# A change to a kernel

A Trainium2 kernel in raw Bass. Each change is traced through the code before it is run; then its result is given, and at the end why.

## The inputs

From the reference program:

~~~python
D_MODEL = 1024
BATCH = 1
SEQ = 512
DEPTH = 1
D_MIX = D_MODEL
D_A = D_MIX // 2
D_B = D_MIX - D_A
N_HEADS_A = 8
HEAD_DIM_A = D_A // N_HEADS_A
N_GROUPS_B = 8
GROUP_DIM_B = D_B // N_GROUPS_B
CHUNK = 128
CONV_WIDTH = 31
D_IN = 2 * D_A + 2 * D_B
D_FF = -(-8 * D_MODEL // (3 * 256)) * 256
N_MOD = 6
EPS = 1e-6
DEPTH_2 = 2
HEAD_DIM = 64
FOX_HEADS = 8
NSA_HEADS = 8
NSA_KV_GROUPS = 2
NSA_GROUP_SIZE = NSA_HEADS // NSA_KV_GROUPS
CMP_BLOCK = 32
CMP_STRIDE = 16
SLC_BLOCK = 64
N_SELECT = 16
WINDOW = 512
Q_BLOCK = 128
POOL_WINDOWS = (2, 4, 8, 16)
POOL_GROUP = D_MODEL // len(POOL_WINDOWS)
FFN_HIDDEN = -(-8 * D_MODEL // (3 * 256)) * 256
RMS_EPS = 1e-6
NEG_INF = -1e30
BIG = 1e30
N_EVEN = (DEPTH_2 + 1) // 2
N_ODD = DEPTH_2 // 2
MIX_WIDTH = (FOX_HEADS + NSA_HEADS) * HEAD_DIM
KV_DIM = NSA_KV_GROUPS * HEAD_DIM
IN_COLS = sum(IN_SIZES)
_drawn_inputs = setup_inputs
def setup_inputs(seed=0):
    out = dict(first_inputs(seed))
    for name, value in second_inputs(seed + 1).items():
        if name != "x":
            out[name + "_2"] = value
    return out
def setup_inputs(seed=0):
    import zlib
    import numpy as np
    out = dict(_drawn_inputs(seed))
    spreads = {}
    factors = {'b_in': 4.644, 'a_ln_g': 4.483, 'a_ln_b': 8.0, 'b_conv_b': 4.27, 'b_gn_b': 6.684}
    for name, (base, spread) in spreads.items():
        noise = np.random.default_rng([zlib.crc32(name.encode()), seed]).standard_normal(out[name].shape)
        drawn = base * np.exp(spread * noise) if base else spread * noise
        out[name] = __import__('jax').numpy.asarray(drawn.astype(out[name].dtype))
    for name, factor in factors.items():
        out[name] = (out[name] * factor).astype(out[name].dtype)
    return out
~~~

## The kernel

This version passes the check below. Parts that the changes do not touch are left out, as marked.

~~~python
from contextlib import ExitStack
import numpy as np
import concourse.bass as bass
from concourse import mybir
F32 = mybir.dt.float32
F32R = mybir.dt.float32r
ALU = mybir.AluOpType
ACT = mybir.ActivationFunctionType
P = 128
S = 512
D = 1024
C = D // P
# ... lines 13 to 18 left out
FF = 2816
CF = FF // P
KH = CF // 2
NH = 8
DH = 64
NCMP = (S // 16) - 1
CMPB = 32
# ... lines 26 to 34 left out
COL = {}
_at = 0
for _n, _w in _SIZES:
    COL[_n] = _at
    _at += _w
NVEC = _at
ADA_N = 8
# ... lines 42 to 48 left out
ROUND, N0, O0 = {}, {}, {}
LAG = 3
_r, _b, _o = R_P1 + 4, 16, 2 + 16
for _n in ("w_out", "ffi0", "ffo0", "att5", "att6", "att_out", "ffi1", "ffo1", "pool", "ffi2", "ffo2"):
    ROUND[_n], N0[_n], O0[_n] = _r, _b, _o
# ... lines 54 to 56 left out
def build_program(nc, xT, vec, ada_w, w_in, w_out, ffi, ffo, ln_rows, ws, bs, att_w, att_out, bf, pe, w1, w2,
                  pool_w, f2i, f2o, outT):
    ctx = ExitStack()
    with ctx:
        def sb(name, shape, dt=F32):
            return ctx.enter_context(nc.sbuf_tensor(name, shape, dt))
        def sem(name):
            return ctx.enter_context(nc.semaphore(name))
        RAW = [sb(f"raw{i}", [P, KH * P]) for i in range(4)]
        WH = [sb(f"w_hi{i}", [P, KH * P], F32R) for i in range(2)]
        WL = [sb(f"w_lo{i}", [P, KH * P], F32R) for i in range(2)]
        X = sb("x_res", [P, C, S])
# ... lines 69 to 71 left out
        HH = sb("h_hi", [P, C, S], F32R)
        with ExitStack() as sub:
            HS = sub.enter_context(nc.sbuf_tensor("h_scratch", [P, C, S], F32))
        HL = sb("h_lo", [P, C, S], F32R)
        TMP = sb("tmp", [P, 2, S])
        TMP2 = sb("tmp2", [P, 2, S])
        IDN = sb("ident", [P, P])
        VEC = sb("vec_sb", [P, NVEC])
        MOD = sb("mod", [P, 64])
        GS = sb("gs", [P, 3, C])
        PG = sb("pool_gs", [P, C])
        CACT = sb("c_act", [P, C])
        ONE = sb("ones", [P, P])
        STAT = sb("stat", [P, 16])
        NHALF = sb("nhalf", [P, 4])
        SEL4 = sb("row_group", [P, 4])
        AE = [RAW[3][:, D:D + 2 * P], RAW[2][:, D:D + 2 * P]] + [HS[:, 0, 2 * P * i:2 * P * i + 2 * P] for i in range(2)]
        ACC = TMP2[:, 0, :]
        DG = TMP2[:, 1, :]
        LX, LA, LE = TMP[0:NH, 0, :], TMP[0:NH, 1, :], TMP2[0:NH, 0, :]
        RQ0 = DG
        PS = [ctx.enter_context(nc.psum_tensor(f"bank{i}", [P, S], F32)) for i in range(2)]
        QB = ctx.enter_context(nc.psum_tensor("bank23", [P, 2, S], F32))
        TB = ctx.enter_context(nc.psum_tensor("bank45", [P, 2, S], F32))
# ... lines 96 to 102 stand in the diff
            U = lb("u_act", [P, CA, S])
            V = lb("v_act", [P, CA, S])
            Y = lb("y_pad", [P, CA, S + TAPS])
# ... lines 106 to 124 left out
        with ExitStack() as life:
            def lb2(name, shape, dt=F32):
                return life.enter_context(nc.sbuf_tensor(name, shape, dt))
            with ExitStack() as sub:
                W1B = sub.enter_context(nc.sbuf_tensor("w1b", [P, 2, CMPB, DH], F32))
            AH = lb2("ao_hi", [P, C, S], F32R)
            AL = lb2("ao_lo", [P, C, S], F32R)
            with ExitStack() as sub:
# ... lines 133 to 139 stand in the diff
            KS = lb2("k_slc", [P, S])
            KW = lb2("k_win", [P, S])
            VF = lb2("vf", [P, S])
# ... lines 143 to 145 left out
            SELB = lb2("c_selector", [P, NH, P], F32R)
# ... lines 147 to 150 left out
            MSK = lb2("mask", [P, S])
# ... lines 152 to 161 left out
            ALB = lb2("alibi", [P, 2, S])
# ... lines 163 to 166 left out
        with ExitStack() as life:
            def lb3(name, shape, dt=F32):
                return life.enter_context(nc.sbuf_tensor(name, shape, dt))
            FH = lb3("hid_hi", [P, CF, S], F32R)
            FL = lb3("hid_lo", [P, CF, S], F32R)
            M = lb3("m_out", [P, C, S])
            RQ = M[:, 0, :]
            SXM, SMM = HS[:, 6, :], HS[:, 7, :]
# ... lines 175 to 180 stand in the diff
        ev = [sem(f"bank{i}_evacuated") for i in range(2)]
        raw_used = sem("raw_block_used")
        ld_ada = [sem(f"ada_block_loaded{i}") for i in range(4)]
# ... lines 184 to 191 left out
        const_ready, pool_chain, c_ready, mod_ready = (sem(n) for n in (
# ... lines 193 to 206 left out
        n_lo = sem("normed_chunk_lo")
        n_xm = sem("x_times_m")
        n_xms = sem("x_times_m_summed")
        n_mms = sem("m_squares_summed")
        n_st = sem("next_mean_square_steps")
# ... lines 212 to 217 stand in the diff
                self.sq, self.used, self.acc, self.t, self.hi, self.lo = at
                self.acc_end = at[2] + n_acc_
        kinds = (("n1", C, 1, C - 1, C, C, C), ("nb", CA, 1, CA - 1, CA, CA, CA), ("na", CA, 1, CA - 1, CA, CA, CA),
                 ("n2", C, 1, C, C, C, C), ("nf", C, 1, C, C, 0, 0), ("q0", 0, 1, 0, 0, C, C),
                 ("r1", C, 1, C, C, 0, 0), ("q1", 0, 1, 0, 0, C, C), ("r2", C, 1, C, C, 0, 0),
                 ("q2", 0, 1, 0, 0, 0, 0), ("r3", C, 1, C, C, 0, 0), ("q3", 0, 1, 0, 0, C, C),
                 ("r4", C, 1, C, C, 0, 0))
        nj, at = {}, [0] * 6
# ... lines 226 to 240 stand in the diff
                with eng.Fori(0, n) as g:
                    body(g, False)
            if not uniform:
                body(count - 1, True)
        def follow(name):
            return {"w_out": (C, ROUND["ffi0"]), "ffi0": (KH, ROUND["ffo0"]), "ffo0": (C, ROUND["att5"]),
                    "att5": (C, ROUND["att6"]), "att6": (C, ROUND["att_out"]), "att_out": (C, ROUND["ffi1"]),
# ... lines 248 to 250 left out
        def is_last(name, g, t):
            return isinstance(g, int) and g == G[name] - 1 and t == 3
        def last_split(name, step):
            kc, rnd = follow(name)
            step(N0[name] + 4 * G[name] + 1, 1, 1, kc, rnd)
        def phase_splits(name, eng, step, evac, hold=False):
            kc, nxt = kc_of(name), follow(name)
            uniform = nxt is not None and nxt[0] == kc and not hold
            def body(g, last):
                for t in range(4):
                    n = N0[name] + 4 * g + t
                    if t < 2:
                        step(n + 2, t % 2, t + 2, kc, ROUND[name] + g)
                    elif not last:
                        step(n + 2, t % 2, t - 2, kc, ROUND[name] + g + 1)
                    elif nxt is not None and not (hold and t == 3):
# ... lines 267 to 276 stand in the diff
            for k in range(kc):
                if ready is not None:
                    pe_.wait_ge(n_lo, ready + k + 1)
                w_h, w_l = WH[par][:, k * P:(k + 1) * P], WL[par][:, k * P:(k + 1) * P]
                pe_.matmul(bank[:, :], w_h, hi[:, k0 + k, :], start=start and k == 0, stop=False)
                pe_.matmul(bank[:, :], w_h, lo[:, k0 + k, :], start=False, stop=False)
                last = pe_.matmul(bank[:, :], w_l, hi[:, k0 + k, :], start=False, stop=stop and k == kc - 1)
                if between is not None and k < kc - 1:
                    between(k)
            last.then_inc(mm, 1)
        def pe_phase(name, hi, lo, ready, behind_first):
            def up(g, t, lows=None):
                nc.tensor.wait_ge(ev[t % 2], O0[name] // 2 + 2 * g + t // 2)
# ... lines 290 to 297 left out
        def pe_phase_renewed(name, q):
            pe_, n = nc.tensor, N0[name]
            def part(t, k):
                w_h, w_l = WH[t][:, k * P:(k + 1) * P], WL[t][:, k * P:(k + 1) * P]
# ... lines 302 to 329 left out
        def pe_down(name, hid_ready, behind_first=None):
            def down(g, t):
                if t % 2 == 0:
                    nc.tensor.wait_ge(ev[t // 2], O0[name] // 2 + g)
# ... lines 334 to 344 left out
        def pe_sum(nj_):
            nc.tensor.wait_ge(n_acc, nj_.acc_end)
# ... lines 347 to 357 stand in the diff
                                     stop=i == TC - 1, skip_group_check=True)
            m.then_inc(n_used, 1)
        def pe_bcast(nj_, bank=None):
            nc.tensor.wait_ge(n_dg, nj_.turn)
            nc.tensor.matmul((RB if bank is None else bank)[:, :], ONE[:, :], DG, start=True, stop=True).then_inc(n_rb, 1)
        def pe_sum_cross(nj_, js):
            if js == 0:
                nc.tensor.wait_ge(coef, 4)
                nc.tensor.matmul(NS[:, 12:13], ONE[:, :], CACT[:, 0:1], start=True, stop=True)
            nc.tensor.wait_ge(n_xms, 9 * js + 9)
            nc.tensor.wait_ge(n_mms, 9 * js + 9)
            for a, acc in enumerate((SXM, SMM)):
                for i in range(TC):
                    m = nc.tensor.matmul(NS[:, 4 + 4 * a + i:5 + 4 * a + i], acc[:, i * P:(i + 1) * P], ONE[:, 0:1],
                                         start=True, stop=True)
            m.then_inc(n_used, 1)
        def pe_bcast_next(nj_):
            nc.tensor.wait_ge(n_dg, nj_.turn)
            nc.tensor.matmul(RB2[:, :], ONE[:, :], DG, start=True, stop=True).then_inc(n_rb, 1)
# ... lines 377 to 379 left out
        def dve_diag(nj_, width, mean=True):
# ... lines 381 to 426 left out
        def act_parts(nj_, K, k0=0, shift=None, behind=None):
            for k in range(K):
# ... lines 429 to 431 left out
                else:
                    nc.scalar.activation(HH[:, k0 + k, :], TMP[:, k % 2, :], ACT.Identity,
                                         bias=shift(k)).then_inc(n_hi, 1)
                if behind is not None:
                    behind(k)
        def dve_parts(nj_, K, src, gain, k0=0, shift=None, bank=None, between=None, before_low=None):
            nc.vector.wait_ge(n_rb, nj_.turn)
            def low(k):
# ... lines 440 to 462 left out
        def dve_gated(nj_, name, m, b, gate0, last=False, crossed=False):
            cnt = O0[name] // 2
            nc.vector.wait_ge(mm, m[1])
            nc.vector.scalar_tensor_tensor(X[:, bass.ds(m[0], 1), :], PS[b][:, :].rearrange("p (a s) -> p a s", a=1),
                                           MOD[:, bass.ds(gate0 + m[0], 1)], X[:, bass.ds(m[0], 1), :],
                                           ALU.mult, ALU.add).then_inc(ev[b], 1)
            if last:
                return
            nc.vector.wait_ge(n_sq, nj_.sq + m[0] + 1)
            nc.vector.wait_ge(n_acc, nj_.acc + m[0] + 1)
            nc.vector.tensor_tensor(ACC, ACC, TMP[:, b, :], ALU.add).then_inc(n_acc, 1)
            if crossed:
                dve_with_shift(m[0])
                dve_with_gain(m[0], b)
        def dve_with_shift(m):
            nc.vector.wait_ge(n_xms, m + 1)
            nc.vector.scalar_tensor_tensor(SXM.rearrange("p (a s) -> p a s", a=1), X[:, bass.ds(m, 1), :],
                                           GS[:, 1, bass.ds(m, 1)], SXM.rearrange("p (a s) -> p a s", a=1),
                                           ALU.mult, ALU.add).then_inc(n_xms, 1)
        def dve_with_gain(m, b):
            nc.vector.wait_ge(n_sg, m + 1)
            nc.vector.wait_ge(n_mms, m + 1)
            nc.vector.tensor_tensor(SMM, SMM, TMM[:, b, :], ALU.add).then_inc(n_mms, 1)
        def act_gated(nj_, name, m, b, half, gain=None):
            nc.scalar.wait_ge(ev[b], O0[name] // 2 + half + 1)
            nc.scalar.activation(TMP[:, b:b + 1, :], X[:, bass.ds(m, 1), :], ACT.Square).then_inc(n_sq, 1)
            if gain is not None:
                nc.scalar.activation(TMM[:, b:b + 1, :], X[:, bass.ds(m, 1), :], ACT.Square,
                                     scale=GS[:, gain, bass.ds(m, 1)]).then_inc(n_sg, 1)
# ... lines 492 to 645 left out
        def _(sp):
            sp.dma_start(VEC[:, :], vec).then_inc(ld_vec, 16)
            def load(s, src, width):
                sp.dma_start(RAW[s][:, 0:width], src).then_inc(ld[s], 16)
# ... lines 650 to 679 left out
            for n in range(12):
# ... lines 681 to 686 left out
                if n == 9:
                    sp.dma_start(LNR[:, :, :], ln_rows.rearrange("(o a) n -> o a n", o=1).to_broadcast([P, 2, DA])).then_inc(ld_ln, 16)
                    sp.dma_start(WS[:, :, :], ws).then_inc(ld_ws, 16)
# ... lines 690 to 692 left out
            for t in range(4):
                sp.wait_ge(wlo, 13 + t)
                load(t, w_out[t], C * P)
                ada_loads(sum(ADA_STEPS[:12 + t]) + 4)
            for t in range(4):
                sp.wait_ge(wlo, N0["w_out"] + t + 1)
                load(t, w_out[4 + t], C * P)
                ada_loads(min(sum(ADA_STEPS[:17 + t]) + 4, ADA_B))
            def stream(name, src, width, base=0, first=0):
                with sp.Fori(first, G[name]) as g:
                    for s in range(4):
                        sp.wait_ge(wlo, N0[name] + 4 * g + s - 3)
# ... lines 705 to 712 stand in the diff
            for s in range(4):
                sp.wait_ge(wlo, N0["ffi2"] - 3 + s)
                load(s, pool_w[s], 4 * P)
            for s in range(4):
                sp.wait_ge(raw_used, ADA_A + s + 1)
                load(s, f2i[44 + s], C * P)
            stream("ffi2", f2i, C * P, base=44, first=1)
            stream("ffo2", f2o, KH * P, base=16)
            for k in range(C):
                sp.wait_ge(xs[4], k + 1)
                sp.dma_start(outT[:, k, :], X[:, k, :]).then_inc(store_done, 16)
            sp.wait_ge(store_done, 16 * C)
        @blk.gpsimd
        def _(pool):
# ... lines 727 to 779 left out
            pool.wait_ge(n_lo, nj["n2"].lo + C)
# ... lines 781 to 785 left out
            for i in range(ADA_C):
# ... lines 787 to 793 left out
                if i + 2 < ADA_C:
                    pool.wait_ge(late_used, i + 1)
# ... lines 796 to 801 stand in the diff
            chain(pool.memset(W2B[:, :, :], 0.0))
            for h in range(2):
# ... lines 804 to 806 left out
            chain(pool.iota(DM[:, :], pattern=[[1, S]], base=-(S - P), channel_multiplier=-1,
# ... lines 808 to 812 left out
            chain(pool.affine_select(out=DC[:, :, :], in_=DC[:, :, :], compare_op=ALU.is_ge, fill=NEG,
                                     base=-(CMPB - 1), pattern=[[P, TC], [-16, NCMP]], channel_multiplier=1))
            chain(pool.memset(CM[:, :, :], 1.0))
            chain(pool.affine_select(out=CM[:, :, :], in_=CM[:, :, :], compare_op=ALU.is_ge, fill=0.0,
                                     base=-(CMPB - 1), pattern=[[P, TC], [-16, NCMP]], channel_multiplier=1))
# ... lines 818 to 850 left out
        def _(pe_):
# ... lines 852 to 858 left out
            def ada_rows(j, sem_, count):
                pe_.wait_ge(sem_, count)
                acc = AAC[:, j % 2, :] if j < ADA_N - 2 else LACC[:, j - ADA_N + 2, :]
                bank = PS[4] if j == ADA_N - 1 else PS[5]
# ... lines 863 to 877 left out
            def first_two(n, bank_count, order, ready, at=None):
                def part(t, k, e):
                    w_h, w_l = WH[t][:, k * P:(k + 1) * P], WL[t][:, k * P:(k + 1) * P]
                    pe_.matmul(PS[t][:, :], w_h, HH[:, k, :], start=e == 0, stop=False)
                    pe_.matmul(PS[t][:, :], w_h, HL[:, k, :], start=False, stop=False)
                    return pe_.matmul(PS[t][:, :], w_l, HH[:, k, :], start=False, stop=e == C - 1)
                for step in range(C + LAG):
                    if step >= LAG:
                        if step == LAG:
                            pe_.wait_ge(ev[1], bank_count)
                            pe_.wait_ge(wlo, n + 2)
                        m = part(1, order[step - LAG], step - LAG)
                    if at is not None:
                        at(step)
                    if step < C:
                        if step == 0:
                            pe_.wait_ge(ev[0], bank_count)
                            pe_.wait_ge(wlo, n + 1)
                        pe_.wait_ge(n_lo, ready + step + 1)
                        m0 = part(0, order[step], step)
                        if step == C - 1:
                            m0.then_inc(mm, 1)
                m.then_inc(mm, 1)
# ... lines 901 to 999 left out
            for n in range(2, C):
                pe_.wait_ge(ev[n % 2], O0["w_out"] // 2 + n // 2)
# ... lines 1002 to 1006 left out
            pe_sum_last(nj["n2"])
            pe_bcast(nj["n2"])
            ada_rows(5, ada_used, C * 4)
            pe_phase("ffi0", HH, HL, nj["n2"].lo, lambda: ada_turn(5))
            ada_rows(6, late_used, C)
            ada_rows(7, late_used, 2 * C)
            def last_turns():
# ... lines 1014 to 1035 stand in the diff
                    m = pe_.transpose(bank[:, i * P:(i + 1) * P], src[:, i * P:(i + 1) * P], IDN[:, :])
                m.then_inc(done, 1)
            pe_.wait_ge(ld_att, 16 * 4)
            for kv in range(2):
                pe_.wait_ge(a5["ke"], kv + 1)
# ... lines 1041 to 1050 left out
            def lin_step(name, j, k, first=None, last=None):
                t, n = j % 2, N0[name] + j
                hi, lo = (AH, AL) if name == "att_out" else (HH, HL)
                if first is None:
                    first, last = k == 0, k == C - 1
# ... lines 1056 to 1058 left out
                w_h, w_l = WH[t][:, k * P:(k + 1) * P], WL[t][:, k * P:(k + 1) * P]
# ... lines 1060 to 1091 left out
            def qk(it, x):
                kind, i = PAIRS[x]
                par = it % 2
# ... lines 1095 to 1108 left out
                else:
                    L = (i + 1) * P
# ... lines 1111 to 1139 left out
            def pv(it, x):
# ... lines 1141 to 1147 left out
                bank = PS[6] if kind == "fox" else PS[7]
# ... lines 1149 to 1218 left out
            def pool_windows(g):
                pe_.wait_ge(p10["window"], g + 1)
                pe_.wait_ge(p10["zt"], TC * (g + 1))
                for mo in range(2):
                    pe_.wait_ge(ev[mo], O0["pool"] // 2 + g)
                    for i in range(TC):
                        n = P + (2 ** (g + 1) - 1 if i < TC - 1 else 0)
                        m = pe_.matmul(PS[mo][:, i * P:i * P + n], ZT[:, i, 256 * g + P * mo:256 * g + P * mo + P],
                                       PA[:, 0 if i == 0 else 1, g, 0:n], start=i == 0, stop=i == TC - 1,
                                       skip_group_check=True)
# ... lines 1229 to 1242 left out
        def _(act):
# ... lines 1244 to 1250 left out
            def group_silu(c):
                act.wait_ge(j1["gx"], c + 1)
                act.activation(CV[:, c, :], CV[:, c, :], ACT.Silu, bias=vcol("gn_b", c),
                               scale=vcol("gn_g", c)).then_inc(j1["yb"], 1)
# ... lines 1255 to 1291 left out
            for n in range(16):
# ... lines 1293 to 1306 left out
                elif n < 12:
                    if n == 8:
                        act.wait_ge(j1["y"], CA)
                    act.activation(V[:, n - 8, :], PS[b][:, :], ACT.Gelu, bias=vcol("b_in", n)).then_inc(ev[b], 1)
                else:
                    act.activation(U[:, n - 12, :], PS[b][:, :], ACT.Gelu, bias=vcol("b_in", n)).then_inc(ev[b], 1)
                if n in (8, 14):
                    ada_flatten(2 + n // 14)
            def last_square(k):
                if k == 1:
                    act.wait_ge(j1["ya"], CA)
                    act.activation(sq_p1(3), YA[:, 3, :], ACT.Square).then_inc(n_sq, 1)
# ... lines 1319 to 1321 left out
            phase_splits("w_out", act, act_step,
                         lambda g, t: act_gated(nj["n2"], "w_out", 4 * g + t, t % 2, 2 * g + t // 2), hold=True)
            last_split("w_out", act_step)
            act_parts(nj["n2"], C, shift=lambda k: MOD[:, 24 + k:25 + k])
            ada_flatten(5)
# ... lines 1327 to 1345 stand in the diff
                    act.activation(LE, LA, ACT.Exp, scale=-1.0).then_inc(a5["ex"], 1)
                    act.wait_ge(a5["ex"], 1)
                    act.activation(LA, LE, ACT.Ln, bias=1.0).then_inc(a5["lnx"], 1)
                elif (g, t) == (1, 2):
                    act.wait_ge(a5["vt"], 1)
                    act.activation(VST[:, :, :], PS[4][:, :].rearrange("p (a b) -> p a b", a=TC), ACT.Copy).then_inc(a5["vtc"], 1)
                elif (g, t) == (1, 3):
                    for kv in range(2):
                        act.wait_ge(a5["hc"], kv + 1)
                        for h in range(2):
                            q = slice(64 * h, 64 * h + NCMP)
                            ins = act.activation(G0[q, kv, :], PS[2 + kv][q, 0:DH], ACT.Gelu_apprx_tanh)
# ... lines 1358 to 1364 stand in the diff
                    for kv in range(2):
                        act.wait_ge(a5["g1t"], kv + 1)
                        act.activation(G1[:, kv, :], PS[2 + kv][:, 128:128 + NCMP], ACT.Copy).then_inc(a5["g1"], 1)
                elif sl == 6:
                    for kv in range(2):
                        act.wait_ge(a5["kc2"], kv + 1)
                        act.activation(KCF[:, kv, :], PS[2 + kv][:, 256:256 + NCMP], ACT.Copy).then_inc(a5["kcf"], 1)
                elif sl == 9:
                    act.wait_ge(a5["vct"], 1)
                    act.activation(VCT[:, :], PS[2][0:NCMP, 384:384 + P], ACT.Copy).then_inc(a5["vctc"], 1)
                    act.wait_ge(a5["vt"], 2)
                    act.activation(VWT[:, :, :], PS[5][:, :].rearrange("p (a b) -> p a b", a=TC), ACT.Copy).then_inc(a5["vtc"], 1)
# ... lines 1377 to 1388 left out
            def exp(it, x):
# ... lines 1390 to 1396 left out
                else:
                    L = (i + 1) * P
# ... lines 1399 to 1443 left out
            for g in range(4):
                act.wait_ge(ld[g], 16 * (ROUND["pool"] + 1))
                for k in range(2):
                    ins = act.activation(PWG[:, g, 256 * k:256 * k + 256], RAW[g][:, 256 * k:256 * k + 256], ACT.Copy,
                                         scale=vcol("norm_g2", 32 + 2 * g + k))
# ... lines 1449 to 1451 left out
            def pool_scaled(g):
                act.wait_ge(n_rs, nj["q2"].count)
                for i in range(TC):
                    act.wait_ge(p10["z"], 2 * g + i // 2 + 1)
                    act.activation(ZT[:, i, 256 * g:256 * g + 256],
                                   PS[2 + 2 * (g % 2) + i // 2][:, 256 * (i % 2):256 * (i % 2) + 256], ACT.Copy,
                                   scale=STAT[:, 12 + i:13 + i]).then_inc(p10["zt"], 1)
            def pool_squares(o):
# ... lines 1460 to 1465 left out
                act.activation(ACC if o == 0 else TMP[:, b, :], PS[b][:, :], ACT.Square,
                               scale=vcol("pool_s", o)).then_inc(n_sq, 1)
# ... lines 1468 to 1470 left out
                act.activation(SMM if o == 0 else TMM[:, b, :], PS[b][:, :], ACT.Square,
                               scale=PG[:, o:o + 1]).then_inc(ev[b], 1)
# ... lines 1473 to 1482 left out
        def _(dve):
# ... lines 1484 to 1642 left out
            gain(1, 32, "norm2").then_inc(mod_ready, 1)
            dve_diag(nj["n2"], D, mean=False)
            last_split("w_out", dve_step)
            dve.wait_ge(mod_ready, 7)
# ... lines 1647 to 1649 left out
            dve.wait_ge(ff[0]["hid_lo"], CF)
            dve.wait_ge(ada_sum, ADA_N)
            dve.tensor_tensor(MOD[:, 40:64], PS[5][:, 40:64], VEC[:, COL["ada_b"] + 40:COL["ada_b"] + 64], ALU.add).then_inc(mod_ready, 1)
            dve.wait_ge(mod_ready, 8)
            gain(2, 56, "normf").then_inc(mod_ready, 1)
            dve.wait_ge(mod_ready, 9)
            b_ = MOD[:, 48:56]
            dve.tensor_tensor(GS[:, 0, :], b_, VEC[:, COL["norm_g2"]:COL["norm_g2"] + C], ALU.mult).then_inc(coef, 1)
            dve.tensor_tensor(GS[:, 1, :], b_, GS[:, 2, :], ALU.mult).then_inc(coef, 1)
# ... lines 1659 to 1674 stand in the diff
                dve.scalar_tensor_tensor(HL[:, k, :], X[:, k, :], vcol("norm_g2", k), HH[:, k, :].bitcast(F32), ALU.mult,
                                         ALU.subtract).then_inc(n_lo, 1)
# ... lines 1677 to 1700 stand in the diff
                elif g == 1:
                    dst = (KS, VF, KW, VF)[t]
                    if t == 3:
                        dve.wait_ge(a5["vt"], 1)
                    dve.tensor_tensor(dst[:, :], bank[:, :], RQ0, ALU.mult).then_inc(ev[b], 1)
# ... lines 1706 to 1713 stand in the diff
                                      ALU.add)
                    dve.tensor_tensor(KE[:, kv, :, 16:32], src[:, 1:NCMP + 1, :],
                                      pe_v[:, :, 16:32].to_broadcast([P, NCMP, 16]), ALU.add).then_inc(a5["ke"], 1)
                if (g, t) == (0, 3):
                    dve.wait_ge(a5["lnx"], 1)
                    dve.scalar_tensor_tensor(LE, LX, 0.0, LA, ALU.min, ALU.subtract).then_inc(a5["lf"], 1)
                    dve.wait_ge(a5["lf"], 2)
                    dve.tensor_tensor_scan(LF[:, :], ONES_ROW, LE, 0.0, ALU.mult, ALU.add).then_inc(a5["cs"], 1)
                elif (g, t) == (1, 0):
                    dve.wait_ge(const_ready, 3)
                    dve.memset(CR[:, :].bitcast(F32), 0.0).then_inc(a5["cr"], 1)
                    dve.tensor_copy(SELB[:, :, :], SI[:, :].rearrange("p (h t) -> p h t", t=1).to_broadcast([P, NH, P])).then_inc(a5["cr"], 1)
                elif (g, t) == (1, 1):
                    dve.wait_ge(a5["ngt"], 1)
                    dve.tensor_copy(GT[:, :, :], PS[5][:, :].rearrange("p (i t) -> p i t", i=TC)[:, :, 0:3 * NH]).then_inc(a5["ctc"], 1)
                    dve.wait_ge(a5["cr"], 1)
                    dve.wait_ge(a5["cs"], 1)
                    for r in (0, 64):
                        dve.tensor_copy(CR[r:r + NH, :], LF[:, :]).then_inc(a5["ctc"], 1)
                    dve.wait_ge(a5["ctc"], 2)
                    for r in (32, 96):
                        dve.tensor_tensor(CR[r:r + NH, :], LF[:, :], CR[0:NH, :].bitcast(F32), ALU.subtract).then_inc(a5["cr"], 1)
# ... lines 1736 to 1742 stand in the diff
                dve.wait_ge(mm, N0["att6"] + j + 1)
                if t == 2 and p == 0:
                    dve.wait_ge(a5["vt"], 2)
                elif t == 2:
                    dve.wait_ge(a6["fvt"], p)
                dst = (FQ[p % 2], FK[p % 2], VF, NQ[p % 2])[t]
                if t in (0, 3):
                    dve.scalar_tensor_tensor(dst[:, :], PS[t % 2][:, :], 0.125, RQ0, ALU.mult, ALU.mult).then_inc(ev[t % 2], 1)
                else:
                    dve.tensor_tensor(dst[:, :], PS[t % 2][:, :], RQ0, ALU.mult).then_inc(ev[t % 2], 1)
# ... lines 1753 to 1763 left out
            def score(it, x):
# ... lines 1765 to 1783 left out
                else:
                    L = (i + 1) * P
                    for half in range(2):
                        bias = MSK[:, S - L:S] if kind == "fox" else ALB[:, half, S - L:S]
# ... lines 1788 to 1790 left out
            def norm(it, x):
# ... lines 1792 to 1814 left out
                else:
                    L = (i + 1) * P
# ... lines 1817 to 1912 left out
def _blocks(w):
    k, m = w.shape
    return w.reshape(k // P, P, m // P, P).transpose(2, 1, 0, 3).reshape(m // P, P, k)
# ... lines 1916 to 1919 left out
def _layout(a):
# ... lines 1921 to 1929 left out
    vec = np.concatenate([
# ... lines 1931 to 1933 left out
        _cols(a["pool_scale_2"][0])], axis=1)
    f = _blocks(a["w_ffn_in"][0])
    gu = lambda g_, u_: np.stack([g_, u_], axis=1).reshape(2 * CF, P, D)
    t = a["attn_w_in_2"][0]
    fq, fk, fv = (t[:, 512 * i:512 * (i + 1)] for i in range(3))
    ffw, nq, rest, ng = t[:, 1536:1544], t[:, 1544:2056], t[:, 2056:2824], t[:, 2824:2848]
# ... lines 1940 to 1946 stand in the diff
    pw = a["pool_w_2"][0].reshape(4, 2, P, 2, P).transpose(0, 2, 1, 3, 4).reshape(4, P, 4 * P)
    out = {
        "xT": a["x"][0].T.reshape(C, P, S).transpose(1, 0, 2), "vec": vec,
        "ada_w": np.concatenate([a["ada_w"][0], a["ada_f_w"]], axis=1).reshape(C, P, ADA_N, D).transpose(
            2, 0, 1, 3).reshape(ADA_N * C, P, D),
        "w_in": np.concatenate(order), "w_out": _blocks(a["w_out"][0]), "ffi": gu(f[:CF], f[CF:]),
        "ffo": _down(a["w_ffn_out"][0]), "ln_rows": np.stack([a["a_ln_g"][0], a["a_ln_b"][0]]),
# ... lines 1954 to 1973 left out
~~~

## The check

Each version is built for the chip and then run in the instruction-level simulator with its race detector on. The run must end, and the outputs must be finite and agree with the reference within bounds. A version can fail by a data race, a semaphore race, a deadlock, NaN or inf, wrong values, a read of memory that it has not written, or a refusal by the build. The simulator fills memory that was never written with NaN and refuses most reads of bytes that still belong to an earlier tile.

## Change 1, to the kernel above

~~~diff
--- before.py
+++ after.py
@@ -96,7 +96,7 @@
         PS += [QB[:, 0, :], QB[:, 1, :], TB[:, 0, :], TB[:, 1, :]]
         PS += [ctx.enter_context(nc.psum_tensor(f"bank{i}", [P, S], F32)) for i in (6, 7)]
         NS, RB, RB2 = PS[6], PS[7], PS[5]
-        PAD = sb("pad_to_row", [P, 8])
+        GL = sb("lead_gain", [P, C])
         with ExitStack() as life:
             def lb(name, shape, dt=F32):
                 return life.enter_context(nc.sbuf_tensor(name, shape, dt))
@@ -133,7 +133,7 @@
                 KE = sub.enter_context(nc.sbuf_tensor("ke", [P, 2, NCMP, CMPB], F32))
             SC = lb2("scores", [P, 4, 2 * S])
             PT = lb2("p_t", [P, 2, 2 * S])
-            NG = PT[0:3 * NH, 0, 0:S]
+            NG = PT[32:32 + 3 * NH, 0, 0:S]
             FQ = [lb2(f"fq{i}", [P, S]) for i in range(2)]
             FK = [lb2(f"fk{i}", [P, S]) for i in range(2)]
             NQ = [lb2(f"nq{i}", [P, S]) for i in range(2)]
@@ -175,6 +175,11 @@
             TXM, TMM = HS[:, 2:4, :], HS[:, 4:6, :]
             LW, LACC = (M[:, 4 * i:4 * i + 4, :].rearrange("p (r a) s -> p r (a s)", r=2) for i in range(2))
         with ExitStack() as life:
+            life.enter_context(nc.sbuf_tensor("final_lead_gap", [P, 2 * CF, S], F32))
+            FLL = life.enter_context(nc.sbuf_tensor("final_lead_lo", [P, C, S], F32R))
+            FSH = life.enter_context(nc.sbuf_tensor("final_shift_halves", [P, C, 2], F32R))
+            FBI = life.enter_context(nc.sbuf_tensor("final_lead_bias", [P, 2], F32))
+        with ExitStack() as life:
             ZT = life.enter_context(nc.sbuf_tensor("pool_z_tok", [P, TC, D], F32))
         ld = [sem(f"raw_loaded{i}") for i in range(4)]
         whi, wlo, mm = sem("w_hi_ready"), sem("w_lo_ready"), sem("block_multiplied")
@@ -212,6 +217,9 @@
         rq_ready = sem("token_scale_in_sbuf")
         n_sg = sem("gained_squares")
         coef = sem("shift_products")
+        f_hi, f_lo, f_sh = sem("final_lead_hi_ready"), sem("final_lead_lo_ready"), sem("final_shift_halves_ready")
+        f_rb, f_rf, f_step = sem("final_lead_broadcast"), sem("final_lead_scale"), sem("final_lead_step")
+        f_bias, f_lx, f_ng, f_ks = (sem("final_lead_" + k) for k in ("bias", "forget", "gates", "keys"))
         class Norm:
             def __init__(self, count, turn, at, n_acc_):
                 self.count, self.turn = count, turn
@@ -226,15 +234,15 @@
         for q, (k, *counts) in enumerate(kinds):
             nj[k] = Norm(q + 1, q + 1 - (q > [n for n, *_ in kinds].index("q2")), at, counts[2])
             at = [a + b for a, b in zip(at, counts)]
-        def split_hi(n, par, s, kc, rnd, first=False):
+        def split_hi(n, par, s, kc, rnd, first=False, count=1):
             nc.scalar.wait_ge(ld[s], 16 * (rnd + 1))
             if not first:
                 nc.scalar.wait_ge(mm, n - 1)
-            nc.scalar.activation(WH[par][:, 0:kc * P], RAW[s][:, 0:kc * P], ACT.Copy).then_inc(whi, 1)
-        def split_lo(n, par, s, kc):
+            nc.scalar.activation(WH[par][:, 0:kc * P], RAW[s][:, 0:kc * P], ACT.Copy).then_inc(whi, count)
+        def split_lo(n, par, s, kc, count=1):
             nc.vector.wait_ge(whi, n + 1)
             nc.vector.tensor_tensor(WL[par][:, 0:kc * P], RAW[s][:, 0:kc * P],
-                                    WH[par][:, 0:kc * P].bitcast(F32), ALU.subtract).then_inc(wlo, 1)
+                                    WH[par][:, 0:kc * P].bitcast(F32), ALU.subtract).then_inc(wlo, count)
         def groups(eng, count, uniform, body):
             n = count if uniform else count - 1
             if n:
@@ -267,10 +275,14 @@
                         step(n + 2, t % 2, t - 2, nxt[0], nxt[1])
                     evac(g, t)
             groups(eng, G[name], uniform, body)
+        def no_block(n):
+            return isinstance(n, int) and n == N0["att5"]
         def act_step(n, par, s, kc, rnd):
-            split_hi(n, par, s, kc, rnd)
+            if not no_block(n):
+                split_hi(n, par, s, kc, rnd)
         def dve_step(n, par, s, kc, rnd):
-            split_lo(n, par, s, kc)
+            if not no_block(n):
+                split_lo(n, par, s, kc)
         def block(n, par, kc, hi, lo, k0, bank, start, stop, ready=None, between=None):
             pe_ = nc.tensor
             pe_.wait_ge(wlo, n + 1)
@@ -347,11 +359,13 @@
             for i in range(TC):
                 m = nc.tensor.matmul(NS[:, i:i + 1], ACC[:, i * P:(i + 1) * P], ONE[:, 0:1], start=True, stop=True)
             m.then_inc(n_used, 1)
-        def pe_sum_last(nj_):
+        def pe_sum_last(nj_, no_block=False):
             nc.tensor.wait_ge(n_acc, nj_.acc_end)
             for i in range(TC):
-                nc.tensor.matmul(NS[:, i:i + 1], ACC[:, i * P:(i + 1) * P], ONE[:, 0:1], start=i == 0, stop=False,
-                                 skip_group_check=True)
+                m = nc.tensor.matmul(NS[:, i:i + 1], ACC[:, i * P:(i + 1) * P], ONE[:, 0:1], start=i == 0, stop=False,
+                                     skip_group_check=True)
+                if i == 0 and no_block:
+                    m.then_inc(mm, 1)
             nc.tensor.wait_ge(n_sq, nj_.sq + C)
             for i in range(TC):
                 m = nc.tensor.matmul(NS[:, i:i + 1], TMP[:, 1, i * P:(i + 1) * P], ONE[:, 0:1], start=False,
@@ -705,8 +719,13 @@
                         load(s, src[bass.ds(base + 4 * g + s, 1), :, :].rearrange("a p n -> (a p) n"), width)
             stream("ffi0", ffi, C * P)
             stream("ffo0", ffo, KH * P)
-            stream("att5", att_w, C * P)
-            stream("att6", att_w, C * P, base=8)
+            sp.wait_ge(wlo, N0["att5"] - 3)
+            sp.sem_inc(ld[0], 16)
+            for s in range(1, 4):
+                sp.wait_ge(wlo, N0["att5"] + s - 3)
+                load(s, att_w[s - 1], C * P)
+            stream("att5", att_w, C * P, base=-1, first=1)
+            stream("att6", att_w, C * P, base=7)
             stream("att_out", att_out, C * P)
             stream("ffi1", f2i, C * P)
             stream("ffo1", f2o, KH * P)
@@ -796,6 +815,7 @@
                     late_load(i + 2, ada_w[ADA_A + ADA_B + i + 2])
             pool_rsqrt(nj["nf"])
             pool_rsqrt_next(nj["q0"])
+            pool.wait_ge(mm, N0["att5"] + 3)
             pool.dma_start(BF[:, :], bf).then_inc(ld_small, 16)
             for h in range(2):
                 pool.dma_start(PEB[64 * h:64 * h + 64, :, :], pe).then_inc(ld_small, 16)
@@ -1014,22 +1034,61 @@
                 ada_turn(6)
                 ada_turn(7)
             pe_down("ffo0", ff[0]["hid_lo"], last_turns)
-            pe_sum_last(nj["nf"])
-            pe_bcast(nj["nf"])
-            pe_sum_cross(nj["q0"], 0)
+            pe_sum_last(nj["nf"], no_block=True)
             def lin(name, g, t, ready=None, between=None):
                 pe_.wait_ge(ev[t % 2], O0[name] // 2 + 2 * g + t // 2)
                 block(N0[name] + 4 * g + t, t % 2, C, HH, HL, 0, PS[t % 2], True, True, ready, between)
-            first_two(N0["att5"], O0["att5"] // 2, range(C), nj["q0"].lo,
-                      lambda step: pe_bcast_next(nj["q0"]) if step == 6 else None)
-            lin("att5", 0, 2)
-            lin("att5", 0, 3)
+            def att_part(w, low, k):
+                w_h, w_l = WH[w][:, k * P:(k + 1) * P], WL[w][:, k * P:(k + 1) * P]
+                pe_.matmul(PS[w][:, :], w_h, HH[:, k, :], start=k == 0, stop=False)
+                pe_.matmul(PS[w][:, :], w_h, low[:, k, :], start=False, stop=False)
+                return pe_.matmul(PS[w][:, :], w_l, HH[:, k, :], start=False, stop=k == C - 1)
+            n5, cnt5 = N0["att5"], O0["att5"] // 2
+            for e, w in enumerate((1, 0)):
+                pe_.wait_ge(ev[w], cnt5 + e)
+                pe_.wait_ge(wlo, n5 + e + 2)
+                for k in range(C):
+                    if e == 0:
+                        pe_.wait_ge(f_lo, k + 1)
+                    m = att_part(w, FLL, k)
+                    if e == 1:
+                        m.then_inc(f_step, 1)
+                    if e == 0 and k == 3:
+                        pe_bcast(nj["nf"])
+                        pe_.matmul(PS[3][:, :], ONE[:, :], DG, start=True, stop=True).then_inc(f_rb, 1)
+                if e == 0:
+                    pe_.wait_ge(f_sh, 2)
+                for k in range(C):
+                    for half, w_ in enumerate((WH[w], WL[w])):
+                        m = pe_.matmul(PS[2][:, 2 * e:2 * e + 2], w_[:, k * P:(k + 1) * P], FSH[:, k, :],
+                                       start=e == 0 and k == 0 and half == 0, stop=e == 1 and k == C - 1 and half == 1,
+                                       skip_group_check=True)
+                m.then_inc(mm, 1)
+                if e == 0:
+                    pe_sum_cross(nj["q0"], 0)
+            for step in range(C + LAG):
+                if step < C:
+                    if step == 0:
+                        pe_.wait_ge(ev[1], cnt5 + 1)
+                        pe_.wait_ge(wlo, n5 + 4)
+                    pe_.wait_ge(n_lo, nj["q0"].lo + step + 1)
+                    m = att_part(1, HL, step)
+                    if step == C - 1:
+                        m.then_inc(mm, 1)
+                if step >= LAG:
+                    if step == LAG:
+                        pe_.wait_ge(ev[0], cnt5 + 2)
+                        pe_.wait_ge(wlo, n5 + 5)
+                    m = att_part(0, HL, step - LAG)
+                if step == C - 1:
+                    pe_bcast_next(nj["q0"])
+            m.then_inc(mm, 1)
+            lin("att5", 1, 1)
             pe_.wait_ge(a5["ng"], 1)
             for i in range(TC):
-                m = pe_.transpose(PS[5][:, i * P:i * P + 3 * NH], NG[:, i * P:(i + 1) * P], IDN[0:3 * NH, 0:3 * NH])
+                m = pe_.transpose(PS[5][:, i * P:i * P + 3 * NH], NG[:, i * P:(i + 1) * P],
+                                  IDN[32:32 + 3 * NH, 32:32 + 3 * NH])
             m.then_inc(a5["ngt"], 1)
-            lin("att5", 1, 0)
-            lin("att5", 1, 1)
             def v_turn(dst, bank, wait_for, cnt, done, src):
                 pe_.wait_ge(wait_for, cnt)
                 for i in range(TC):
@@ -1327,19 +1386,40 @@
             phase_splits("ffi0", act, act_step, lambda g, t: act_ffi("ffi0", ff[0], g, t))
             ada_flatten(6)
             ada_flatten(7)
-            phase_splits("ffo0", act, act_step,
-                         lambda g, t: act_gated(nj["nf"], "ffo0", 2 * g + t // 2, t // 2, g, 2) if t % 2 else None, hold=True)
-            last_split("ffo0", act_step)
+            act.wait_ge(coef, 1)
+            act.activation(FSH[:, :, 0], GS[:, 0, :], ACT.Copy).then_inc(f_sh, 1)
+            act.wait_ge(mod_ready, 10)
+            def renewed(g, t):
+                m, b = 2 * g + t // 2, t // 2
+                if not t % 2:
+                    return
+                if is_last("ffo0", g, t):
+                    act_gated(nj["nf"], "ffo0", m, b, g)
+                    split_hi(N0["att5"] + 1, 1, 1, C, ROUND["att5"], count=2)
+                    act.activation(TMM[:, b:b + 1, :], X[:, m:m + 1, :], ACT.Square, scale=GS[:, 2, m:m + 1]).then_inc(n_sg, 1)
+                else:
+                    act_gated(nj["nf"], "ffo0", m, b, g, 2)
+                act.activation(HH[:, bass.ds(m, 1), :], X[:, bass.ds(m, 1), :], ACT.Copy,
+                               scale=GL[:, bass.ds(m, 1)]).then_inc(f_hi, 1)
+            phase_splits("ffo0", act, act_step, renewed, hold=True)
+            split_hi(N0["att5"] + 2, 0, 2, C, ROUND["att5"])
             for k in range(C):
                 act.wait_ge(n_t, nj["nf"].t + k + 1)
                 act.activation(X[:, k, :], TMP[:, k % 2, :], ACT.Identity, bias=MOD[:, 48 + k:49 + k]).then_inc(xs[0], 1)
+                act.wait_ge(f_step, k + 1)
                 act.activation(HH[:, k, :], TMP[:, k % 2, :], ACT.Identity, bias=GS[:, 0, k:k + 1],
                                scale=vcol("norm_g2", k)).then_inc(n_hi, 1)
+                if k == 0:
+                    act.wait_ge(f_rb, 1)
+                    act.activation(FK[0][:, :], PS[3][:, :], ACT.Copy).then_inc(f_rf, 1)
+                if k == 2:
+                    split_hi(N0["att5"] + 3, 1, 3, C, ROUND["att5"])
+            split_hi(N0["att5"] + 4, 0, 0, C, ROUND["att5"] + 1)
             act.wait_ge(n_rb, nj["q0"].turn)
             act.activation(RQ0, RB2[:, :], ACT.Copy).then_inc(rq_ready, 1)
             def beside5(g, t):
                 if (g, t) == (0, 1):
-                    act.wait_ge(ev[1], O0["att5"] // 2 + 1)
+                    act.wait_ge(f_ng, 1)
                     act.activation(NG, NG, ACT.Sigmoid).then_inc(a5["ng"], 1)
                 elif (g, t) == (0, 2):
                     act.wait_ge(a5["abs"], 1)
@@ -1358,7 +1438,8 @@
                         ins.then_inc(a5["g0"], 1)
             for g in range(2):
                 for t in range(4):
-                    split_hi(N0["att5"] + 4 * g + t + 2, t % 2, (t + 2) % 4, C, ROUND["att5"] + g + (t >= 2))
+                    if 4 * g + t >= 3:
+                        split_hi(N0["att5"] + 4 * g + t + 2, t % 2, (t + 2) % 4, C, ROUND["att5"] + g + (t >= 2))
                     beside5(g, t)
             def cmp_tail(sl):
                 if sl == 3:
@@ -1659,16 +1740,39 @@
             dve.tensor_tensor(STAT[:, 8:16], b_, b_, ALU.mult).then_inc(coef, 1)
             dve.wait_ge(coef, 3)
             dve.tensor_reduce(CACT[:, 0:1], STAT[:, 8:16], mybir.AxisListType.X, ALU.add).then_inc(coef, 1)
+            dve.tensor_tensor(GL[:, :], GS[:, 2, :], VEC[:, COL["norm_g2"]:COL["norm_g2"] + C], ALU.mult).then_inc(mod_ready, 1)
+            dve.wait_ge(mod_ready, 10)
             dve_clear_cross(0)
             dve_clear_acc(nj["nf"])
-            phase_splits("ffo0", dve, dve_step, lambda g, t: dve_gated(
-                nj["nf"], "ffo0", (2 * g + t // 2, N0["ffo0"] + 4 * g + t + 1), t // 2, 40,
-                last=is_last("ffo0", g, t), crossed=True) if t % 2 else None, hold=True)
+            dve.wait_ge(f_sh, 1)
+            dve.tensor_tensor(FSH[:, :, 1], GS[:, 0, :], FSH[:, :, 0].bitcast(F32), ALU.subtract).then_inc(f_sh, 1)
+            def final_low(m):
+                dve.wait_ge(f_hi, m + 1)
+                dve.scalar_tensor_tensor(FLL[:, bass.ds(m, 1), :], X[:, bass.ds(m, 1), :], GL[:, bass.ds(m, 1)],
+                                         HH[:, bass.ds(m, 1), :].bitcast(F32), ALU.mult, ALU.subtract).then_inc(f_lo, 1)
+            def renewed(g, t):
+                if not t % 2:
+                    return
+                m, last = 2 * g + t // 2, is_last("ffo0", g, t)
+                dve_gated(nj["nf"], "ffo0", (m, N0["ffo0"] + 4 * g + t + 1), t // 2, 40, last=last, crossed=True)
+                if not last:
+                    final_low(m)
+            phase_splits("ffo0", dve, dve_step, renewed, hold=True)
+            dve_with_shift(C - 1)
+            split_lo(N0["att5"] + 1, 1, 1, C, count=2)
             dve_mean(nj["nf"], D)
-            dve_with_shift(C - 1)
+            dve.sem_inc(ev[0], 1)
+            dve_with_gain(C - 1, 1)
+            final_low(C - 1)
             dve_diag(nj["nf"], D, mean=False)
-            dve_with_gain(C - 1, 1)
-            last_split("ffo0", dve_step)
+            split_lo(N0["att5"] + 2, 0, 2, C)
+            def lead_scaled(e):
+                dve.wait_ge(mm, N0["att5"] + 2 + e)
+                if e == 0:
+                    dve.wait_ge(f_rf, 1)
+                    dve.tensor_tensor(FQ[1][0:64, :], PS[1][0:64, :], FK[0][0:64, :], ALU.mult).then_inc(ev[1], 1)
+                else:
+                    dve.tensor_tensor(FQ[0][:, :], PS[0][:, :], FK[0][:, :], ALU.mult).then_inc(ev[0], 1)
             dve.wait_ge(n_rb, nj["nf"].turn)
             def shifted_low(k):
                 dve.wait_ge(n_hi, nj["q0"].hi + k + 1)
@@ -1677,24 +1781,36 @@
             for k in range(C):
                 dve.scalar_tensor_tensor(TMP[:, k % 2, :], X[:, k, :], GS[:, 2, k:k + 1], RB[:, :], ALU.mult,
                                          ALU.mult).then_inc(n_t, 1)
-                if k == 2:
+                if k == 3:
+                    lead_scaled(0)
+                    split_lo(N0["att5"] + 3, 1, 3, C)
+                if k == 5:
                     dve_next_mean(nj["q0"], 0)
-                if k == 4:
+                if k == 7:
                     diag(nj["q0"], 12)
                 if k >= 1:
                     shifted_low(k - 1)
             shifted_low(C - 1)
+            lead_scaled(1)
+            dve.tensor_reduce(FBI[:, :], PS[2][:, 0:4].rearrange("p (t e) -> p t e", e=2), mybir.AxisListType.X,
+                              ALU.add).then_inc(f_bias, 1)
+            split_lo(N0["att5"] + 4, 0, 0, C)
             def evac5(g, t):
                 bank, b = PS[t % 2], t % 2
-                dve.wait_ge(mm, N0["att5"] + 4 * g + t + 1)
+                if (g, t) >= (0, 3):
+                    dve.wait_ge(mm, N0["att5"] + 4 * g + t + 1)
                 if (g, t) == (0, 0):
                     dve.wait_ge(rq_ready, 1)
-                    dve.tensor_tensor(LX, bank[0:NH, :], RQ0[0:NH, :], ALU.mult).then_inc(ev[0], 1)
+                    dve.wait_ge(f_bias, 1)
+                    dve.wait_ge(ev[1], O0["att5"] // 2 + 1)
+                    dve.scalar_tensor_tensor(LX, FQ[1][0:NH, :], FBI[0:NH, 0:1], RQ0[0:NH, :], ALU.add,
+                                             ALU.mult).then_inc(f_lx, 1)
+                    dve.scalar_tensor_tensor(NG, FQ[1][32:32 + 3 * NH, :], FBI[32:32 + 3 * NH, 0:1],
+                                             RQ0[32:32 + 3 * NH, :], ALU.add, ALU.mult).then_inc(f_ng, 1)
                     dve.wait_ge(ld_small, 16 * 3)
-                    dve.wait_ge(ev[0], O0["att5"] // 2 + 1)
+                    dve.wait_ge(f_lx, 1)
                     dve.tensor_scalar(LX, LX, BF[:, 0:1], None, ALU.add).then_inc(a5["xf"], 1)
                 elif (g, t) == (0, 1):
-                    dve.tensor_tensor(NG, bank[0:3 * NH, :], RQ0[0:3 * NH, :], ALU.mult).then_inc(ev[1], 1)
                     dve.wait_ge(a5["xf"], 1)
                     dve.scalar_tensor_tensor(LA, LX, -1.0, LX, ALU.mult, ALU.max).then_inc(a5["abs"], 1)
                     dve.memset(LF[:, :], 1.0).then_inc(a5["lf"], 1)
@@ -1706,8 +1822,13 @@
                 else:
                     kv = t - 2
                     held = (KS, KW)[kv]
-                    dve.tensor_tensor(held[:, :], bank[:, :], RQ0, ALU.mult).then_inc(ev[b], 1)
-                    dve.wait_ge(ev[b], O0["att5"] // 2 + 2)
+                    if kv == 0:
+                        dve.wait_ge(ev[0], O0["att5"] // 2 + 2)
+                        dve.scalar_tensor_tensor(held[:, :], FQ[0][:, :], FBI[:, 1:2], RQ0, ALU.add, ALU.mult).then_inc(f_ks, 1)
+                        dve.wait_ge(f_ks, 1)
+                    else:
+                        dve.tensor_tensor(held[:, :], bank[:, :], RQ0, ALU.mult).then_inc(ev[b], 1)
+                        dve.wait_ge(ev[b], O0["att5"] // 2 + 2)
                     src = held[:, :].rearrange("p (n j) -> p n j", j=16)
                     pe_v = PEB[:, kv:kv + 1, :]
                     dve.tensor_tensor(KE[:, kv, :, 0:16], src[:, 0:NCMP, :], pe_v[:, :, 0:16].to_broadcast([P, NCMP, 16]),
@@ -1736,7 +1857,8 @@
             ONES_ROW = ONE[0:NH, 0:1].to_broadcast([NH, S])
             for g in range(2):
                 for t in range(4):
-                    split_lo(N0["att5"] + 4 * g + t + 2, t % 2, (t + 2) % 4, C)
+                    if 4 * g + t >= 3:
+                        split_lo(N0["att5"] + 4 * g + t + 2, t % 2, (t + 2) % 4, C)
                     evac5(g, t)
             def att_block(j):
                 t, p = j % 4, j // 4
@@ -1940,7 +2062,8 @@
     pad = lambda m: np.concatenate([m, np.zeros((D, P - m.shape[1]), m.dtype)], axis=1)
     pair = lambda m: m.reshape(m.shape[0], 2, 4, DH).transpose(0, 2, 1, 3).reshape(m.shape[0], 512)
     nqb, fqb, fkb, fvb = _blocks(pair(nq)), _blocks(fq), _blocks(fk), _blocks(fv)
-    att = np.concatenate([_blocks(pad(ffw)), _blocks(pad(ng)), _blocks(rest)] +
+    gates = pad(np.concatenate([ffw, np.zeros((D, 32 - NH), ffw.dtype), ng], axis=1))
+    att = np.concatenate([_blocks(gates), _blocks(rest)] +
                          [x[c:c + 1] for c in range(4) for x in (fqb, fkb, fvb, nqb)])
     ow = a["attn_w_out_2"][0]
     ow = np.concatenate([ow[:512], ow[512:].reshape(2, 4, DH, D).transpose(1, 0, 2, 3).reshape(512, D)])
~~~

### Trace

1. Hunks in order.
   - PAD [P,8] becomes GL [P,8].
   - NG moves to PT partitions 32:56.
   - FLL is laid over the M region, past a gap, with FSH and FBI just behind it.
   - New semaphores f_*.
   - split_hi and split_lo take `count`.
   - `no_block` drops block N0["att5"].
   - pe_sum_last gives that block's mm increment.
   - SP gives ld[0] 16 and shifts the att_w indices (base -1, base 7).
   - Pool waits mm N0+3.
   - PE runs two lead blocks on PS[1] and PS[0], with FSH products in PS[2] and a broadcast in PS[3].
   - ACT writes HH early and FK[0].
   - DVE reorders the end of ffo0, scales the leads into FQ, and evac5 reads them.
   - The host packs both gates into one block.

2. Block numbering, with N = N0["att5"]. After ffo0, whi = wlo = mm = N. In the last group t=2 would step block N, and `no_block` skips it; t=3 is held. `split_hi(N+1, 1, 1, count=2)` waits mm ≥ N and brings whi to N+2. split_lo waits whi N+2 and brings wlo to N+2. The i==0 sum matmul brings mm to N+1. Leads e=0 and e=1 give N+2 and N+3, the two blocks after them N+4 and N+5. evac5(0,3) waits N+4 and evac5(1,0) waits N+5. The numbers agree.

3. Loads. Slot 0 gets no block in round ROUND and `sp.sem_inc(ld[0], 16)` stands in for it, after wlo ≥ N-3 shows that the last real slot 0 block was consumed. Slots 1..3 get att_w[0..2]. The stream from g=1, s=0 reads -1+4+0 = 3. att6 begins at 7, which is one gates block plus six rest blocks. The host order matches: ffw in columns 0..7, ng in 32..55.

4. ev counts, with c = O0["att5"]//2. PE e=0 needs ev[1] ≥ c. PE e=1 needs ev[0] ≥ c+1, which `dve.sem_inc(ev[0], 1)` gives. lead_scaled(0) brings ev[1] to c+1 and lead_scaled(1) brings ev[0] to c+2. The next two blocks wait exactly those, and evac5(0,3) brings ev[1] to c+2 for lin(1,1). The bare sem_inc comes after DVE waited n_sq for m=6, which ACT posts only after ev[0] = c, so the two increments are ordered.

5. Can PE, ACT and DVE wait in a circle? ACT k=0 needs f_step 1, so PE must have passed e=0 and have wlo N+3; DVE gives that before its loop. DVE k=3 needs mm N+2, f_rf and whi N+4; ACT gives the last after its k=2, which needs n_t 3, already posted. DVE k=7 needs the q0 rsqrt, fed from k=5. PE's step 3 needs wlo N+5, and DVE reaches it after shifted_low(7) with no help from a later PE instruction. Pool's mm N+3 wait precedes the ld_small that DVE wants at (0,0), and PE reaches N+3 earlier. No cycle.

6. PS[2] flags: start only at e=0, k=0, half 0, on columns 0:2. Columns 2:4 have clear bits and so are overwritten first, then accumulated, as the Trainium skill's PSUM page describes for groups in disjoint columns. `(t e)` reduces 0,1 to FBI column 0 (gates) and 2,3 to column 1 (first rest block), which evac5(0,2) reads. The value is (r·Wᵀ(GL·X) + Wᵀ(b·g))·r2, the same product as before.

7. HH[:, k] is rewritten only after `act.wait_ge(f_step, k + 1)`, and both leads have read it by then. DG is rewritten at k=7, after f_rf, hence after the PS[3] matmul. HL[:, 6] and HL[:, 7] lie on SXM and SMM. They are written after next_mean at k=5, which follows the cross sum. These hold.

8. Is NG legal? FQ[1], FBI, RQ0 and NG all start at partition 32, and the transpose uses IDN[32:56, 32:56]. Its PS[5] target was read by ACT (RQ0 copy) before a5["ng"]. Fine.

9. FBI is written after mm N+3, the same count that frees Pool to write layer-two constants. FBI sits at offset 106,496 + 64 of the shared region. Whether a constant reaches that offset depends on sizes left out, and the SBUF total depends on NVEC and omitted lines too. Neither can be decided here.

10. The DVE reorder at the end of ffo0. Before: gated(7), dve_mean, dve_with_shift(7). After: gated(7), `dve_with_shift(C - 1)`, split_lo, dve_mean. What orders the X[:, 7, :] write before its read? The last group at t=3 issues, with m=7, b=1:
   - `dve.wait_ge(mm, N)`
   - scalar_tensor_tensor writing X[:, 7, :], `.then_inc(ev[1], 1)`
   - `if last: return`, so the n_sq and n_acc waits are skipped.

   The hold skips the split at t=3, and the renewed callback skips final_low when last. The next DVE instructions are `wait_ge(n_xms, 8)` and a scalar_tensor_tensor that reads X[:, 7, :].

11. Does n_xms 8 imply that write? pe_sum_cross waits for 9, so the clear gives 1 and the eight shifts give 8. The value 8 is therefore reached with the shift for m=6, which was issued before gated(7). It says nothing about gated(7). No wait on ev[1] = c stands between the two instructions.

12. Does DVE's own order close it? The Trainium skill's VectorE page says that the DRAIN does not make a same-engine read after write safe: the tail of a just-written tile was measured stale without a semaphore. For m=0..6, the shift follows `wait_ge(n_sq, ...)`, which ACT posts after waiting ev[b], so X is complete. In the old order, the m=7 shift followed dve_mean, which must take the sums; PE gives those only after n_sq ≥ nj.sq + C, again behind ACT's ev[1] wait. The move removed that cover. Other DVE chains in this file carry explicit waits for the same hazard: f_lx before reading LX, f_ks before reading held, mod_ready 10 for GL.

13. Neighbours of the find: split_lo(N+1) reads RAW and WH behind whi. dve_with_gain(7) waits n_sg and reads TMM. final_low(7) waits f_hi 8, which ACT posts after ev[1]. These are covered; only the shift is bare.

14. Forecast: counts, data and the wait graph hold. The unordered pair is DVE's write of X[:, 7, :] and the immediate DVE read in dve_with_shift(7). It exists on every schedule and is met at the end of ffo0, before any FBI question. The race detector should report it. The remaining chance is that it accepts same-engine order.

Verdict before the run: it fails with a data race (chance of passing: 9 in 100).

### Result

The version failed with a data race.

~~~text
RaceCondition: Single-core race (core 0)
READ(x_res) without proper synchronization with prior op WRITE(x_res) which is DVE instruction #373, but this READ is only synchronized with DVE instructions through #370.
Prior Instruction I-7863 : DVE TensorScalarPtr wait:S[block_multiplied]>=84 out=[dt.float32@x_res_set+3584:[[4096, 128], [1, 512]]] in=[dt.float32@bank1_set:[[512, 128], [1, 512]], dt.float32@mod_set+47:[[64, 128], [1, 1]], dt.float32@x_res_set+3584:[[4096, 128], [1, 512]]] op0=AluOpType.mult reverse0=False op1=AluOpType.add reverse1=False apply_transpose=False is_tensor_scalar_addr=False is_scalar_tensor_tensor=True is_tensor_tensor_scan=False negate_second_output=False  update:S[bank1_evacuated]++1
Current Instruction I-7865 : DVE TensorScalarPtr wait:S[x_times_m_summed]>=8 out=[dt.float32@h_scratch_set+3072:[[4096, 128], [1, 512]]] in=[dt.float32@x_res_set+3584:[[4096, 128], [1, 512]], dt.float32@gs_set+15:[[24, 128], [1, 1]], dt.float32@h_scratch_set+3072:[[4096, 128], [1, 512]]] op0=AluOpType.mult reverse0=False op1=AluOpType.add reverse1=False apply_transpose=False is_tensor_scalar_addr=False is_scalar_tensor_tensor=True is_tensor_tensor_scan=False negate_second_output=False  update:S[x_times_m_summed]++1
~~~

## Trying a fix

Step 10 of the trace already found this: I-7863, the m=7 gated update, writes `x_res_set+3584`, and I-7865, `dve_with_shift(C - 1)`, reads it behind only `x_times_m_summed` 8. The repair supplies a wait on I-7863's own `bank1_evacuated` increment, count `O0["att5"] // 2`.

~~~diff
--- before.py
+++ after.py
@@ -1759,4 +1759,5 @@
                     final_low(m)
             phase_splits("ffo0", dve, dve_step, renewed, hold=True)
+            dve.wait_ge(ev[1], O0["att5"] // 2)
             dve_with_shift(C - 1)
             split_lo(N0["att5"] + 1, 1, 1, C, count=2)
~~~

The new wait needs exactly the last increment of `ev[1]` in ffo0, the count that PE also asks for before lead e=0, so the write of `X[:, 7, :]` is complete before the shift reads it. The awaited update is an earlier DVE instruction and depends on nothing later, so no circle arises. No space or count changes. The main risk is a second fault so far hidden: `FBI` under a layer-two constant, or a later ordering in the reshaped att5. Chance of passing: 66 in 100.

The patched version passed the check.

The patched version passed the check; it was not run on a chip. The wait cures the fault: it asks for the completion increment of the very write that the shift reads. It orders only DVE behind its own last update, so it gives up only the issue of that shift before the write has completed. The moved shift and the `count=2` split stay where the change put them, and no second place needed mending.

## Why change 1 failed

The deciding rule is in the Trainium skill's VectorE page: the DRAIN does not make a same-engine read after write safe, and a copy of the tail of a tile the previous operation had just written was measured stale. With no DVE operation between the two here, a chip may be exposed too (not run; that page measured a tail and a per-partition scalar, not a whole row). Before the change `dve_mean(nj["nf"], D)` stood between them and likely waited for PE's sums; its body is not printed.

The trace in hindsight. The forecast was right, and steps 10 to 12 decided it. Step 12 rested on the unprinted body of `dve_mean` for the old protection. Step 9 left the FBI offset and the SBUF total open on left-out lines. The patched version keeps both and passes, so the check objects to neither, nor to the counts, wait graph and operands of steps 2 to 8. For the chip that pass settles nothing.

To carry over. When a DVE call is moved ahead of one that waited on other engines, check that its remaining waits cover every earlier DVE write of bytes that it reads. Count whether the semaphore value it awaits can be reached without that write.
